# A change to a kernel

A Trainium2 kernel in Tile. Each change is traced through the code before it is run; then its result is given, and at the end why.

## The inputs

From the reference program:

~~~python
D_MODEL = 1024
BATCH = 1
SEQ = 2048
DEPTH = 2
GRID_W = 64
CHUNK = 128
Q_BLOCK = 128
D_A = D_MODEL // 2
H_A = 8
HD_A = D_A // H_A
D_B = D_MODEL // 2
HEAD_DIM = 64
H_B = D_B // HEAD_DIM
KV_HEADS = 2
Q_PER_KV = H_B // KV_HEADS
D_KV = KV_HEADS * HEAD_DIM
ROPE_AXIS_DIM = HEAD_DIM // 2
ROPE_THETA = 10000.0
EPS = 1e-6
SPLITS = (D_A, D_A, D_A, D_B, D_KV, D_KV, D_B)
D_IN = sum(SPLITS)
D_MIX = D_A + D_B
kernel_name = "hybrid_gmlp_axial_gqa_encoder"
_drawn_inputs = setup_inputs
def setup_inputs(seed: int = 0) -> dict:
    key = jax.random.key(seed)
    ks = jax.random.split(key, 12)
    f32 = jnp.float32
    x = jax.random.normal(ks[0], (BATCH, SEQ, D_MODEL), f32)
    w_in = jax.random.normal(ks[1], (DEPTH, D_MODEL, D_IN), f32) * D_MODEL ** -0.5
    w_out = jax.random.normal(ks[2], (DEPTH, D_MIX, D_MODEL), f32) * D_MIX ** -0.5
    pre_g = 1.0 + 0.05 * jax.random.normal(ks[3], (DEPTH, D_MODEL), f32)
    post_g = 1.0 + 0.05 * jax.random.normal(ks[4], (DEPTH, D_MODEL), f32)
    ln_a_g = 1.0 + 0.05 * jax.random.normal(ks[5], (DEPTH, D_A), f32)
    ln_a_b = 0.02 * jax.random.normal(ks[6], (DEPTH, D_A), f32)
    spatial_w = jax.random.normal(ks[7], (DEPTH, H_A, CHUNK, CHUNK), f32) * CHUNK ** -0.5
    spatial_b = 1.0 + 0.05 * jax.random.normal(ks[8], (DEPTH, H_A, CHUNK), f32)
    q_norm_g = 1.0 + 0.05 * jax.random.normal(ks[9], (DEPTH, HEAD_DIM), f32)
    k_norm_g = 1.0 + 0.05 * jax.random.normal(ks[10], (DEPTH, HEAD_DIM), f32)
    return {"x": x, "w_in": w_in, "w_out": w_out, "pre_g": pre_g, "post_g": post_g,
            "ln_a_g": ln_a_g, "ln_a_b": ln_a_b, "spatial_w": spatial_w, "spatial_b": spatial_b,
            "q_norm_g": q_norm_g, "k_norm_g": k_norm_g}
def setup_inputs(seed=0):
    import zlib
    import numpy as np
    out = dict(_drawn_inputs(seed))
    spreads = {}
    factors = {'ln_a_b': 3.579, 'q_norm_g': 8.0, 'k_norm_g': 8.0}
    for name, (base, spread) in spreads.items():
        noise = np.random.default_rng([zlib.crc32(name.encode()), seed]).standard_normal(out[name].shape)
        drawn = base * np.exp(spread * noise) if base else spread * noise
        out[name] = __import__('jax').numpy.asarray(drawn.astype(out[name].dtype))
    for name, factor in factors.items():
        out[name] = (out[name] * factor).astype(out[name].dtype)
    return out
~~~

## The kernel

This version passes the check below. Parts that the changes do not touch are left out, as marked.

~~~python
from contextlib import ExitStack
import concourse.bass as bass
import concourse.tile as tile
from concourse import bass_utils, mybir
from concourse.bass import ds, ts
from concourse.masks import make_identity
from concourse._compat import with_exitstack
F32 = mybir.dt.float32
F32R = mybir.dt.float32r
F16 = mybir.dt.float16
I32 = mybir.dt.int32
AF = mybir.ActivationFunctionType
# ... lines 13 to 15 left out
DRAM = bass.MemoryType.DRAM
P = 128
D = 1024
ND = D // P
GRP = 512
TPG = GRP // P
NH = 8
HD = 64
NKV = 2
EPS = 1e-6
WB = 256
VW = 2 * HD + 2
VN = 2 * HD + 1
C_U, C_VA, C_GA, C_Q, C_K, C_GB = 0, 512, 1024, 1536, 2048, 2304
RSQRT_MAGIC = float(0x5F3759DF)
EXP_SHIFT = 4.1588830833596715
EXP_BITS = 0x7F800000
V_TOP = float(268 << 23)
# ... lines 34 to 39 stand in the diff
    nc = tc.nc
    S = x.shape[1]
# ... lines 42 to 48 stand in the diff
    fp = ctx.enter_context(tc.tile_pool(name="fp", bufs=12))
    rowp = ctx.enter_context(tc.tile_pool(name="rowp", bufs=5))
    lay = ctx.enter_context(tc.tile_pool(name="lay", bufs=1))
    small = ctx.enter_context(tc.tile_pool(name="small", bufs=2))
    psum = ctx.enter_context(tc.tile_pool(name="psum", bufs=1, space=PSUM))
    dram = ctx.enter_context(tc.tile_pool(name="dram", bufs=1, space=DRAM))
    def big_t(shape, name, dt=F32R):
        return big.tile(shape, dt, name=name, tag="big")
    def w_t(shape, name, dt=F32R):
        return wp.tile(shape, dt, name=name, tag="w")
    def f_t(name, n=GRP, dt=F32):
        return fp.tile([P, n], dt, name=name, tag="f")
    def row_t(name, shape=(P, D), dt=F32):
        return rowp.tile(list(shape), dt, name=name, tag="row")
    def ps_t(name):
        return psum.tile([P, GRP], F32, name=name, tag="ps", bufs=8)
# ... lines 65 to 69 left out
            def f(*args, **kw):
                return tc.keep_in_program_order(call(*args, **kw))
            return f
    PE, ACT, DVE, POOL = Pinned(nc.tensor), Pinned(nc.scalar), Pinned(nc.vector), Pinned(nc.gpsimd)
    ident = const.tile([P, P], F32, name="ident")
    make_identity(nc, ident)
# ... lines 76 to 82 stand in the diff
    gb_d = [dram.tile([P, TPG, NH * HD], F32, name=f"gb_d{g}") for g in range(NG)]
    ya_d = [dram.tile([P, ND // 2, GRP], F32, name=f"ya_d{g}") for g in range(NG)]
    yb_d = [dram.tile([P, ND // 2, 2, GRP], F16, name=f"yb_d{g}") for g in range(NG)]
    h_d = [dram.tile([P, D], F32, name=f"h_d{t}") for t in range((HN - 1) * TPG)]
    a_d = [dram.tile([P, D], F32, name=f"a_d{j}") for j in range(TPG)]
    z_d = [dram.tile([P, 4, GRP], F32, name=f"z_d{g}") for g in range(NG)]
    def x_src(l, t):
        return x[0, t * P:(t + 1) * P, :] if l == 0 else xn_d[l - 1][t]
    def x_dst(l, t):
        return out[0, t * P:(t + 1) * P, :] if l == DEPTH - 1 else xn_d[l][t]
    def rsqrt_steps(ms, n, tag, v):
        y = small.tile([P, n], F32, name="rs_y", tag=f"rs_y{tag}")
        t = small.tile([P, n], F32, name="rs_t", tag=f"rs_t{tag}")
        steps = [lambda: v.tensor_scalar(y.bitcast(I32), ms.bitcast(I32), -0.5, RSQRT_MAGIC, ALU.mult, ALU.add)]
        for _ in range(3):
# ... lines 98 to 104 left out
        steps = [lambda: v.tensor_scalar(m, ss[:, 0:1], ss[:, 1:2], eps, ALU.add, ALU.add),
                 lambda: v.tensor_scalar(z.bitcast(I32), m.bitcast(I32), -0.5, RSQRT_MAGIC, ALU.mult, ALU.add)]
# ... lines 107 to 110 left out
    def rsqrt_rows(parts, v, eps=D * EPS):
        z, steps = rsqrt_rows_steps(parts, v, eps)
        for f in steps:
            f()
        return z
# ... lines 116 to 118 left out
        steps = [lambda: v.scalar_tensor_tensor(m, parts[:, :, 0], eps, parts[:, :, 1], ALU.add, ALU.add),
                 lambda: v.tensor_scalar(z.bitcast(I32), m.bitcast(I32), -0.5, RSQRT_MAGIC, ALU.mult, ALU.add)]
# ... lines 121 to 126 left out
        y, steps = rsqrt_steps(ms, n, tag, nc.vector)
# ... lines 128 to 130 left out
    def top_scale(e, total, v, top):
        ei = e.bitcast(I32)
        v.tensor_scalar(ei, total.bitcast(I32), -0.5, RSQRT_MAGIC, ALU.mult, ALU.add)
        v.tensor_scalar(ei, ei, EXP_BITS, None, ALU.bitwise_and)
        v.tensor_scalar(ei, ei, float(97 << 23), top, ALU.max, ALU.min)
    class Obj:
        pass
# ... lines 138 to 142 left out
        def add(self, delay, f):
            self.jobs.append((self.now + delay, f))
            self.jobs.sort(key=lambda j: j[0])
# ... lines 146 to 153 left out
    bg = Background()
    turned = {}
    PASSES = ((0, 0), (0, 1), (1, 0))
    class Project:
        def __init__(self, l):
            self.l = l
            self.g_col = None
        def norm_col(self):
# ... lines 162 to 183 stand in the diff
            self.two_e, self.two_c = self.cols[:, 4:6], self.cols[:, 6:8]
            self.ysq = lay.tile([P, NG, 4], F32, name="ysq")
        def gains(self):
            l = self.l
            self.gain_q = lay.tile([P, 2, HD], F32, name="gain_q")
# ... lines 189 to 195 left out
        def scale_gains(self, v):
# ... lines 197 to 207 left out
            v.tensor_scalar(self.gain_q, self.gain_q, e, HD ** -0.5, ALU.mult, ALU.mult)
        def spatial_weights(self):
            l = self.l
            self.lng = lay.tile([P, 4], F32, name="lng")
# ... lines 212 to 234 stand in the diff
            nc.sync.dma_start(sb, spatial_b[l:l + 1].rearrange("o g i -> o (g i)"))
            for c in range(4):
                def b(c=c):
                    ps = ps_t("pt")
                    PE.matmul(ps[:, 0:2 * P], lnb[:, c * P:(c + 1) * P], wsT[:, 2 * c * P:(2 * c + 2) * P],
# ... lines 240 to 244 left out
        def load_w(self, cols):
            raw = w_t([P, ND, WB], "w_raw", F32)
            self.fill_w(raw, cols)
            return raw
        def fill_w(self, raw, cols):
            n = WB // len(cols)
# ... lines 251 to 257 stand in the diff
            w.e, w.u, w.hu, w.hu2, w.eps = [col[:, 24 + i:25 + i] for i in range(5)]
            def part(i):
                sl = slice(i * ND // 2, (i + 1) * ND // 2)
                if i == 0 and sums:
                    def f():
                        for d in range(sums):
                            junk = f_t("fb")
                            act.activation(junk[:, 0:WB], raw[:, d], AF.Square, scale=self.g_col[:, d:d + 1],
                                           accum_out=col[:, 18 + d:19 + d])
# ... lines 267 to 278 left out
            def scale():
                ps = ps_t("pe")
                PE.matmul(ps[:, 0:1], ones, sq, start=True, stop=True)
                ei = w.e.bitcast(I32)
                dve.tensor_scalar(ei, ps[:, 0:1].bitcast(I32), -0.5, RSQRT_MAGIC, ALU.mult, ALU.add)
# ... lines 284 to 297 stand in the diff
                dve.tensor_scalar(w.hu, inv, 0.5 / NORM_SCALE, None, ALU.mult)
                dve.tensor_scalar(w.hu2, inv, inv, 0.5 / NORM_SCALE ** 2, ALU.mult, ALU.mult)
# ... lines 300 to 308 stand in the diff
                for f in steps[3:]:
                    f()
            bg.add(delay, later)
            return w
        def hT_jobs(self, g):
# ... lines 314 to 324 stand in the diff
                        nc.sync.dma_start(xt[i], src[:, i * GRP:(i + 1) * GRP])
# ... lines 326 to 380 stand in the diff
                ps = ps_t("pp")
            n = 0
            for a, b in PASSES:
                for d in range(ND):
                    PE.matmul(ps[:, c0:c0 + WB], hT[:, a, d, j * P:(j + 1) * P], w.hl[:, b, d, :],
# ... lines 386 to 454 left out
        def do_q(self, g, banks, b, w):
            qrs = self.norm_rope([ps.rearrange("p (t h d) -> p t h d", t=2, d=HD) for ps in banks], 4,
                                 self.rope_rows(g, self.gain_q), w.eps)
            for i, qr in enumerate(qrs):
                def trans(i=i, qr=qr):
# ... lines 460 to 463 left out
                    hi = f_t("fh", dt=F16).rearrange("p (k t) -> p k t", k=2)
                    lo = f_t("fl", dt=F16).rearrange("p (k t) -> p k t", k=2)
                    nc.scalar.copy(hi, ps)
                    nc.vector.tensor_tensor(lo, ps, hi, ALU.subtract)
                    for a, part in enumerate((hi, lo)):
                        for h in range(2):
                            dst = q_d[g][4 * b + h:4 * b + 4:2, a, :, i * 2 * P:(i + 1) * 2 * P]
                            nc.sync.dma_start(dst.rearrange("k d t -> d k t"),
                                              part[h * HD:(h + 1) * HD])
                bg.add(Q_DELAY + 2 * i, trans)
        def va_stats(self, j, v):
            if j == 0:
                self.mv = small.tile([P, TPG, 2], F32, name="mv_v")
# ... lines 477 to 514 stand in the diff
            nc.sync.dma_start(z, z_d[g][:, c, :])
            th = f_t("fa")
            nc.scalar.activation(th, pg, AF.Tanh, scale=w.hu)
# ... lines 518 to 529 left out
        def scale_v(self):
            v32, v16 = self.kv[2:]
# ... lines 532 to 554 left out
                def f():
                    t = slice(4 * i, 4 * i + 4)
                    hi = v16[:, t, :, HD:2 * HD]
                    nc.scalar.activation(hi, v32[:, t], AF.Copy, scale=e)
                    nc.vector.scalar_tensor_tensor(v16[:, t, :, 0:HD], v32[:, t], e, hi, ALU.mult, ALU.subtract)
                    nc.vector.memset(v16[:, t, :, 2 * HD:VW], 1.0)
# ... lines 561 to 566 left out
        def out_scale(self):
# ... lines 568 to 570 left out
                def load(o=o, c=c):
                    o.row = row_t("wo_row")
                    nc.sync.dma_start(o.row, w_out[self.l, c * P:(c + 1) * P, :])
# ... lines 574 to 577 left out
            def add():
                nc.vector.tensor_reduce(self.e, sq, AX.X, ALU.add)
                nc.vector.tensor_scalar(self.e, self.e, W_SPREAD, None, ALU.mult)
            def scale():
                ps = ps_t("pe")
                PE.matmul(ps[:, 0:1], ones, self.e, start=True, stop=True)
                top_scale(self.e, ps[:, 0:1], nc.vector, float(157 << 23))
                self.scaled_out = True
            self.scaled_out = False
            bg.add(WO_DELAY + WO_STEP * ND + 2, add)
            bg.add(WO_DELAY + WO_STEP * ND + 6, scale)
        def run(self, kv, first, last_jobs, first_wo):
            self.kv = kv
            hTs = {0: first}
# ... lines 592 to 615 stand in the diff
            for b in range(2):
                cols[f"gb{b}"] = [C_GB + b * WB]
# ... lines 618 to 628 stand in the diff
                    pg = self.proj_ch(hTs[g], w[name], 0)
                    pu = self.proj_ch(hTs[g], w[name], P)
                    self.do_gate(g, int(name[1]), pg, pu, w[name])
                    return
                if name == "va":
                    vs = []
                    for j in range(TPG):
                        ps = self.proj_tok(hTs[g], j, w["va0"])
                        self.proj_tok(hTs[g], j, w["va1"], ps, WB)
                        v = f_t("fv")
                        for b in range(2):
                            sl = slice(b * WB, (b + 1) * WB)
# ... lines 641 to 647 stand in the diff
                    self.do_kv(g, banks, w[name])
                elif name[0] == "q":
                    self.do_q(g, banks, int(name[1]), w[name])
                else:
                    self.do_gb(g, banks, int(name[2]), w[name])
            order, todo = [], {}
            def before(*fs):
                todo.setdefault(len(order), []).extend(fs)
            def shift(name, nxt):
                before(lambda: split(name, W_DELAY))
                if nxt:
                    before(lambda: load(nxt))
            def calm():
                bg.most = 2
            def spread_two():
                assert self.scaled
                for b in range(2):
                    nc.vector.tensor_scalar(self.two_e[:, b:b + 1], self.two, w[f"gb{b}"].e, None, ALU.mult)
# ... lines 666 to 695 stand in the diff
                order.append(("va", g))
                if 1 <= g < 3:
                    order.append(("g0", g - 1))
            before(lambda: nc.gpsimd.memset(self.kv[1][HD:HD + 2], 1.0))
# ... lines 700 to 706 stand in the diff
            for g in gs:
                order += [("g2", g), ("g3", g)]
            for n, (name, g) in enumerate(order):
# ... lines 710 to 722 left out
    T_DELAY = 9
    VA_DELAY = 13
    LAG = 3
# ... lines 726 to 730 left out
    WS_DELAY = 18
# ... lines 732 to 734 left out
    def attend(l, kv, nxt):
        k_st, k_lo, _, v16 = kv
        wo = []
        pj = layers[l]
# ... lines 739 to 756 left out
        def at(k, f):
            later.setdefault(k, []).append(f)
# ... lines 759 to 785 left out
        def stack_max(u, pe, act, dve):
# ... lines 787 to 790 left out
            for i in range(2):
                rows = small.tile([TPG, P], F16, name="m_rows", bufs=4)
                if i == 0:
                    hi = rows
                    act.activation(rows, ps[0:TPG, 0:P], AF.Copy, bias=EXP_SHIFT)
                else:
                    dve.scalar_tensor_tensor(rows, ps[0:TPG, 0:P], EXP_SHIFT, hi, ALU.add, ALU.subtract)
                nc.sync.dma_start(m_d[qb][h, i].rearrange("(t p) -> t p", p=P), rows)
        def finish(u, k):
            qb, h = units[u]
# ... lines 801 to 820 stand in the diff
                    PE.transpose(pr.py[:, j * P:(j + 1) * P], pr.o[:, j], ident)
            def split():
                y_hi = f_t("y_hi", dt=F16)
                y_lo = f_t("y_lo", dt=F16)
                ACT.copy(y_hi, pr.py)
                DVE.tensor_tensor(y_lo, pr.py, y_hi, ALU.subtract)
                if (qb, h) == units[-1]:
                    last_y.extend([y_hi, y_lo])
                    return
# ... lines 830 to 841 stand in the diff
            at(k + 6, split)
        post_queue = []
# ... lines 844 to 879 left out
                def load(s=s, j=j):
                    load_ya(s, NG - 1, j)
                    s.o = row_t("o_t")
                def mm(n, c, a, b, hf, s=s):
                    def f():
                        if n == 0:
                            s.ps = ps_t("pout")
                        PE.matmul(s.ps, s.y[:, c, a, :], wo[0][:, b, c, hf * GRP:(hf + 1) * GRP],
                                  start=(n == 0), stop=(n == 11))
                    return f
                def evac(hf, s=s, j=j):
                    def f():
                        ACT.copy(s.o[:, hf * GRP:(hf + 1) * GRP], s.ps)
                        if hf == 1:
                            nc.sync.dma_start(a_d[j], s.o)
                    return f
# ... lines 896 to 916 left out
                def load(s=s, j=j):
                    load_ya(s, qb, j)
                    nc.sync.dma_start(s.y[:, 4:ND], yb_d[qb][:, :, :, j * P:(j + 1) * P])
                def begin(s=s, t=t):
                    s.x = row_t("x_r")
                    nc.sync.dma_start(s.x, x_src(l, t))
                    s.o = row_t("o_t")
                    s.ss = small.tile([P, 2], F32, name="ss_o", bufs=4)
                def mm(n, c, a, b, s, hf):
                    def f():
                        if n == 0:
                            s.ps[hf] = ps_t("pout")
                        product(s, s.y[:, c, a, :], c, b, hf, n == 0, n == 3 * ND - 1)
# ... lines 930 to 981 left out
                def f():
                    x = w_t([P, 2, D], "x_w", F32)
                    for k in range(2):
                        tiles[2 * i + k].x = x[:, k]
                        nc.sync.dma_start(x[:, k], x_src(l, qb * TPG + 2 * i + k))
                return f
            def mm(s, hf, n, c, a, b, stop):
                def f():
                    if n == 0:
                        s.ps[hf] = ps_t("pout")
                    product(s, s.y[:, c - 4, a, :], c, b, hf, n == 0, stop)
                return f
            def rest(s, j, hf):
                def f():
                    if j >= held:
                        s.ps[hf] = ps_t("pout")
                    for n, (a, b) in enumerate(PASSES):
                        product(s, last_y[a][:, j * P:(j + 1) * P], ND - 1, b, hf, n == 0 and j >= held, n == 2)
                return f
            def add(s, hf):
                def f():
                    o = s.o[:, hf * GRP:(hf + 1) * GRP]
                    DVE.tensor_tensor(o, s.ps[hf], o, ALU.add)
                return f
            def square(s, hf):
                def f():
                    ACT.activation(s.ps[hf], s.o[:, hf * GRP:(hf + 1) * GRP], AF.Square,
                                   accum_out=s.ss[:, hf:hf + 1])
# ... lines 1010 to 1044 left out
            def add(hf, z):
                sl = slice(hf * GRP, (hf + 1) * GRP)
                DVE.scalar_tensor_tensor(s.o[:, sl], s.o[:, sl], z, s.x[:, sl], ALU.mult, ALU.add)
                if last and nxt is None:
                    nc.sync.dma_start(x_dst(l, t)[:, sl], s.o[:, sl])
# ... lines 1050 to 1060 left out
                    def f():
                        for g in fs:
                            g()
# ... lines 1064 to 1073 left out
                def scale(hf):
                    sl = slice(hf * GRP, (hf + 1) * GRP)
                    return lambda: DVE.tensor_scalar(s.x[:, sl], s.o[:, sl], zh, None, ALU.mult)
# ... lines 1077 to 1095 left out
        steps = TPG * NG
# ... lines 1097 to 1120 left out
        def p_hi(k):
            return his[k % N_HI]
        def p_f(k):
            return fs[:, k % N_F]
        def p_lo(k):
            return los[k % N_LO]
# ... lines 1127 to 1167 left out
        load, last = last_steps()
# ... lines 1169 to 1185 left out
        for k in range(end + 4):
# ... lines 1187 to 1202 left out
            kb = k - 1
# ... lines 1204 to 1212 left out
            kb = k - LAG
            if 0 <= kb < total:
                u, i = kb // NT, kb % NT
# ... lines 1216 to 1233 stand in the diff
                        fill_to = min(k + 16 + NH * NT, total - LAST_0)
                        at(k + 16, lambda qb=units[u][0]: fill.extend(out_steps(qb)))
        assert not later
# ... lines 1237 to 1247 left out
        bg.flush()
        for f in gb_pieces:
            f()
        while post_queue:
# ... lines 1252 to 1292 stand in the diff
        v_t = big_t([P, 2, NT * NKV * HD], "v_st")
        kv.append(v_t.bitcast(F32)[:, 0].rearrange("p (t k d) -> p t k d", t=NT, k=NKV))
        v_h = v_t.bitcast(F16).rearrange("p a n -> p (a n)")[:, 4 * NT * NKV * HD - NT * NKV * VW:]
        kv.append(v_h.rearrange("p (t k d) -> p t k d", t=NT, k=NKV))
        att = attend(l, kv, layers[l + 1] if l + 1 < DEPTH else None)
        layers[l].run(kv, layers[l].first, *next(att))
        for _ in att:
# ... lines 1300 to 1302 left out
def _rope_table(seq):
# ... lines 1304 to 1306 left out
    parts = []
# ... lines 1308 to 1313 left out
def kernel(**inputs):
# ... lines 1315 to 1324 left out
    for name, a in given:
        arrays[f"in_{name}_dram"] = a
        args.append(nc.dram_tensor(f"in_{name}_dram", a.shape, _mybir.dt.from_np(a.dtype), kind="ExternalInput").ap())
    args.append(nc.dram_tensor("out_0_dram", shape, _mybir.dt.float32, kind="ExternalOutput").ap())
# ... lines 1329 to 1332 left out
~~~

## The check

Each version is built for the chip and then run in the instruction-level simulator with its race detector on. The run must end, and the outputs must be finite and agree with the reference within bounds. A version can fail by a data race, a semaphore race, a deadlock, NaN or inf, wrong values, a read of memory that it has not written, or a refusal by the build. The simulator fills memory that was never written with NaN and refuses most reads of bytes that still belong to an earlier tile. Tile gives a tile its slot at its first write; tiles of one tag take their slots in the order in which the code first writes them, while other ready work may be reordered; a deadlock over slots is found when the kernel is built. The race detector takes semaphore waits and drains, with what follows from them, as order. Queue order serves between TensorE's matmuls and transposes, except in the row-tile case below; on another engine it does not order a compute instruction's write after an earlier compute instruction's read, whatever the distance. It also counts as data races, when nothing orders them, two engines on one PSUM bank and 32-partition quadrant, reads included; two matmuls from different row tiles of one tiling mode into one bank and quadrant; and two Pool instructions in which different Q7 cores both read or both write the same 16 partitions, the cores being counted from each operand's start partition. A wait on an engine's compute instruction covers its earlier compute instructions. Most reads of SBUF or PSUM bytes last written under another tensor's name are refused, padding included.

## Change 1, to the kernel above

~~~diff
--- before.py
+++ after.py
@@ -34,6 +34,7 @@
 NORM_SCALE = -8192.0 / D ** 0.5
 W_SPREAD = 2.0 ** -28
 GATE_TOP = 2.0 ** 33.5
+V_SCALE = 2.0 ** 11
 @with_exitstack
 def encoder(ctx: ExitStack, tc, x, w_in, w_out, pre_g, post_g, ln_a_g, ln_a_b,
             spatial_w, spatial_b, q_norm_g, k_norm_g, rope, out):
@@ -42,7 +43,7 @@
     DEPTH = w_in.shape[0]
     NT = S // P
     NG = S // GRP
-    HN = 3
+    HN = 2
     const = ctx.enter_context(tc.tile_pool(name="const", bufs=1))
     big = ctx.enter_context(tc.tile_pool(name="big", bufs=6))
     wp = ctx.enter_context(tc.tile_pool(name="wp", bufs=7))
@@ -76,7 +77,6 @@
     ones = const.tile([P, P], F32, name="ones")
     nc.vector.memset(ones, 1.0)
     ones1 = ones[0:1]
-    ws_d = dram.tile([P, 2, NH * P], F32, name="ws_d")
     xn_d = [[dram.tile([P, D], F32, name=f"xn_{l}_{t}") for t in range(NT)] for l in range(DEPTH - 1)]
     q_d = [dram.tile([NH, 2, HD, GRP], F16, name=f"q_d{g}") for g in range(NG)]
     m_d = [dram.tile([NH, 2, GRP], F16, name=f"m_d{g}") for g in range(NG)]
@@ -162,22 +162,23 @@
             self.g_col = lay.tile([P, ND], F32, name="g_col")
             nc.sync.dma_start(self.g_col, pre_g[self.l].rearrange("(d p) -> p d", p=P))
         def begin(self):
-            self.w_kv, self.w_gb = Obj(), Obj()
+            self.w_first = [Obj(), Obj()]
             self.norm_col()
-            raw = w_t([P, ND, WB], "w_raw", F32)
-            for i in range(2):
-                ds4 = slice(4 * i, 4 * i + 4)
-                nc.sync.dma_start(raw[:, ds4], w_in[self.l, 4 * i * P:(4 * i + 4) * P, C_K:C_K + WB]
-                                  .rearrange("(d p) e -> p d e", p=P))
-            return self.split_steps(self.w_kv, raw, sums=4)
-        def begin_gb(self):
-            return self.split_steps(self.w_gb, self.load_w([C_GB]))
+            steps = []
+            for n, w in enumerate(self.w_first):
+                raw = w_t([P, ND, WB], "w_raw", F32)
+                def load(i, raw=raw, c=C_GB + n * WB):
+                    ds4 = slice(4 * i, 4 * i + 4)
+                    nc.sync.dma_start(raw[:, ds4], w_in[self.l, 4 * i * P:(4 * i + 4) * P, c:c + WB]
+                                      .rearrange("(d p) e -> p d e", p=P))
+                steps.append(([load], self.split_steps(w, raw, sums=4, lo=POOL if n else DVE)))
+            return steps
         def early_steps(self):
-            self.w_kv, self.w_gb = Obj(), Obj()
+            self.w_first = [Obj(), Obj()]
             raw = big_t([P, 2, ND, WB], "w_big", F32)
-            self.fill_w(raw[:, 0], [C_K])
-            self.fill_w(raw[:, 1], [C_GB])
-            return self.split_steps(self.w_kv, raw[:, 0]), self.split_steps(self.w_gb, raw[:, 1])
+            for n in range(2):
+                self.fill_w(raw[:, n], [C_GB + n * WB])
+            return [self.split_steps(w, raw[:, n]) for n, w in enumerate(self.w_first)]
         def columns(self):
             self.cols = lay.tile([P, 8], F32, name="cols")
             self.two, self.c, self.e, self.eps = [self.cols[:, i:i + 1] for i in range(4)]
@@ -212,23 +213,35 @@
             nc.sync.dma_start(self.lng, ln_a_g[l].rearrange("(t p) -> p t", p=P))
             self.zbias = lay.tile([P, 4, P], F32, name="zbias")
             wsT = row_t("wsT")
+            self.ws = row_t("ws", (P, 2, NH * P), F16)
+            sq = small.tile([P, 4], F32, name="ws_sq", bufs=1)
             for hf in range(2):
                 raw = f_t("fa")
                 nc.sync.dma_start(raw.rearrange("p (g j) -> p g j", g=4),
                                   spatial_w[l, 4 * hf:4 * hf + 4].rearrange("g i j -> i g j"))
-                hi = f_t("fh", dt=F32R)
-                lo = f_t("fl", dt=F32R)
-                def t(hf=hf, raw=raw, hi=hi, lo=lo):
+                def t(hf=hf, raw=raw):
                     ps = ps_t("pt")
                     for g in range(4):
                         PE.transpose(ps[:, g * P:(g + 1) * P], raw[:, g * P:(g + 1) * P], ident)
-                    sl = slice(hf * GRP, (hf + 1) * GRP)
-                    nc.scalar.copy(wsT[:, sl], ps)
-                    nc.scalar.copy(hi, wsT[:, sl])
-                    nc.gpsimd.tensor_tensor(lo, wsT[:, sl], hi.bitcast(F32), ALU.subtract)
-                    nc.sync.dma_start(ws_d[:, 0, sl], hi.bitcast(F32))
-                    nc.sync.dma_start(ws_d[:, 1, sl], lo.bitcast(F32))
+                    nc.scalar.copy(wsT[:, hf * GRP:(hf + 1) * GRP], ps)
+                    nc.scalar.activation(raw, raw, AF.Square, accum_out=sq[:, hf:hf + 1])
                 bg.add(WS_DELAY + 2 * hf, t)
+            def scale():
+                nc.vector.tensor_scalar(sq[:, 2:3], sq[:, 0:1], sq[:, 1:2], W_SPREAD, ALU.add, ALU.mult)
+                ps = ps_t("pe")
+                PE.matmul(ps[:, 0:1], ones, sq[:, 2:3], start=True, stop=True)
+                top_scale(sq[:, 2:3], ps[:, 0:1], nc.vector, float(157 << 23))
+                nc.vector.tensor_scalar(sq[:, 3:4].bitcast(I32), sq[:, 2:3].bitcast(I32), -1.0, float(254 << 23),
+                                        ALU.mult, ALU.add)
+                nc.vector.tensor_scalar(self.lng, self.lng, sq[:, 3:4], 1.0 / V_SCALE, ALU.mult, ALU.mult)
+            def split(hf):
+                sl = slice(hf * GRP, (hf + 1) * GRP)
+                nc.scalar.activation(self.ws[:, 0, sl], wsT[:, sl], AF.Copy, scale=sq[:, 2:3])
+                nc.vector.scalar_tensor_tensor(self.ws[:, 1, sl], wsT[:, sl], sq[:, 2:3], self.ws[:, 0, sl],
+                                               ALU.mult, ALU.subtract)
+            bg.add(WS_DELAY + 5, scale)
+            for hf in range(2):
+                bg.add(WS_DELAY + 20 + 4 * hf, lambda hf=hf: split(hf))
             lnb = f_t("fb")
             nc.sync.dma_start(lnb, ln_a_b[l].partition_broadcast(P))
             sb = row_t("sb_row", (1, D))
@@ -251,7 +264,7 @@
             for i, c in enumerate(cols):
                 nc.sync.dma_start(raw[:, :, i * n:(i + 1) * n],
                                   w_in[self.l, :, c:c + n].rearrange("(d p) e -> p d e", p=P))
-        def split_steps(self, w, raw, act=ACT, dve=DVE, sums=0):
+        def split_steps(self, w, raw, act=ACT, dve=DVE, sums=0, lo=None):
             w.ready = False
             col = small.tile([P, 32], F32, name="w_col", bufs=5)
             top, w.eg, sq, inv = col[:, 0:ND], col[:, ND:2 * ND], col[:, 16:17], col[:, 17:18]
@@ -284,14 +297,19 @@
                 dve.tensor_scalar(ei, ei, EXP_BITS, None, ALU.bitwise_and)
                 dve.tensor_scalar(ei, ei, float(87 << 23), float(187 << 23), ALU.max, ALU.min)
                 dve.tensor_scalar(w.eg, self.g_col, w.e, None, ALU.mult)
+            def high(d):
+                if d == 0:
+                    w.hl = w_t([P, 2, ND, WB], "w_hl", F16)
+                act.activation(w.hl[:, 0, d], raw[:, d], AF.Copy, scale=w.eg[:, d:d + 1])
+            def low(d):
+                (lo or dve).scalar_tensor_tensor(w.hl[:, 1, d], raw[:, d], w.eg[:, d:d + 1], w.hl[:, 0, d],
+                                                 ALU.mult, ALU.subtract)
             def piece(d):
                 def f():
-                    if d == 0:
-                        w.hl = w_t([P, 2, ND, WB], "w_hl", F16)
-                    act.activation(w.hl[:, 0, d], raw[:, d], AF.Copy, scale=w.eg[:, d:d + 1])
-                    dve.scalar_tensor_tensor(w.hl[:, 1, d], raw[:, d], w.eg[:, d:d + 1], w.hl[:, 0, d],
-                                             ALU.mult, ALU.subtract)
+                    high(d)
+                    low(d)
                 return f
+            w.high, w.low = high, low
             def rest():
                 dve.tensor_scalar(inv.bitcast(I32), w.e.bitcast(I32), -1.0, float(254 << 23), ALU.mult, ALU.add)
                 dve.tensor_scalar(w.u, inv, 1.0 / NORM_SCALE, None, ALU.mult)
@@ -300,9 +318,9 @@
                 dve.tensor_scalar(w.eps, w.e, w.e, EPS * NORM_SCALE ** 2, ALU.mult, ALU.mult)
                 w.ready = True
             return [part(0), part(1), square, scale] + [piece(d) for d in range(ND)] + [rest]
-        def split_w(self, raw, delay):
+        def split_w(self, raw, delay, pinned):
             w = Obj()
-            steps = self.split_steps(w, raw, nc.scalar, nc.vector)
+            steps = self.split_steps(w, raw, *((ACT, DVE) if pinned else (nc.scalar, nc.vector)))
             for f in steps[:3]:
                 f()
             def later():
@@ -314,11 +332,10 @@
             hT = big_t([P, 2, ND, GRP], "hT", F16)
             xs = [None] * TPG
             done = self.l > 0 and g < HN
-            single = self.l == 0 and g < 2
-            act, dve = (ACT, DVE) if single else (nc.scalar, nc.vector)
+            act, dve = (nc.scalar, nc.vector) if done else (ACT, DVE)
             parts = small.tile([P, TPG, 2], F32, name="ss_x", bufs=2)
             def load(j):
-                if done and g == 1:
+                if done:
                     src = h_d[(g - 1) * TPG + j]
                     xs[j] = xt = [f_t("x_h") for _ in range(2)]
                     for i in range(2):
@@ -326,55 +343,51 @@
                     return
                 row = row_t("x_t")
                 xs[j] = [row[:, 0:GRP], row[:, GRP:D]]
-                nc.sync.dma_start(row, h_d[(g - 1) * TPG + j] if done else x_src(self.l, g * TPG + j))
+                nc.sync.dma_start(row, x_src(self.l, g * TPG + j))
             def squares(j):
                 junk = ps_t("sq")
                 for i in range(2):
                     act.activation(junk, xs[j][i], AF.Square, accum_out=parts[:, j, i:i + 1])
-            def one(j):
+            def scale(j, z):
+                ACT.activation(xs[j][0], xs[j][0], AF.Copy, scale=z)
+                if self.l == 0 and g == 0 and j == 0:
+                    DVE.tensor_scalar(xs[j][1], xs[j][1], z, None, ALU.mult)
+                else:
+                    POOL.tensor_scalar(xs[j][1], xs[j][1], z, None, ALU.mult)
+            def chain(j):
                 z = small.tile([P, 1], F32, name="rs_x", bufs=4)
                 for f in rsqrt_row_steps(parts[:, j], z, "x", DVE):
                     f()
-                if j == 0:
-                    ACT.activation(xs[j][0], xs[j][0], AF.Copy, scale=z)
-                    DVE.tensor_scalar(xs[j][1], xs[j][1], z, None, ALU.mult)
-                else:
-                    ACT.activation(xs[j][0], xs[j][0], AF.Copy, scale=z)
-                    POOL.tensor_scalar(xs[j][1], xs[j][1], z, None, ALU.mult)
+                return z
+            def one(j):
+                scale(j, chain(j))
             def two(j):
                 z = rsqrt_rows(parts[:, j:j + 2], DVE)
                 for n in range(2):
-                    for i in range(2):
-                        POOL.tensor_scalar(xs[j + n][i], xs[j + n][i], z[:, n:n + 1], None, ALU.mult)
-            def prep(j):
-                def f():
-                    load(j)
-                    if done:
-                        return
-                    squares(j)
-                    if j == TPG - 1:
-                        z = rsqrt_rows(parts, nc.vector)
-                        for n in range(TPG):
-                            for i in range(2):
-                                nc.scalar.activation(xs[n][i], xs[n][i], AF.Copy, scale=z[:, n:n + 1])
-                return f
+                    scale(j + n, z[:, n:n + 1])
             def turn(j, q):
                 ps = ps_t("pt").rearrange("p (d t) -> p d t", d=4)
                 for d in range(4):
                     PE.transpose(ps[:, d, :], xs[j][q][:, d * P:(d + 1) * P], ident)
                 return ps
             turned[id(hT)] = set()
-            def split(j, q, ps):
+            def high(j, q, ps):
+                ds4, sl = slice(4 * q, 4 * q + 4), slice(j * P, (j + 1) * P)
+                act.copy(hT[:, 0, ds4, sl], ps)
+            def low(j, q, ps):
+                ds4, sl = slice(4 * q, 4 * q + 4), slice(j * P, (j + 1) * P)
+                dve.tensor_tensor(hT[:, 1, ds4, sl], ps, hT[:, 0, ds4, sl], ALU.subtract)
                 turned[id(hT)].add((j, q))
-                sl = slice(j * P, (j + 1) * P)
-                ds4 = slice(4 * q, 4 * q + 4)
-                act.copy(hT[:, 0, ds4, sl], ps)
-                dve.tensor_tensor(hT[:, 1, ds4, sl], ps, hT[:, 0, ds4, sl], ALU.subtract)
             def trans(j, q):
-                return lambda: split(j, q, turn(j, q))
+                def f():
+                    ps = turn(j, q)
+                    high(j, q, ps)
+                    low(j, q, ps)
+                return f
             jobs = Obj()
-            jobs.load, jobs.squares, jobs.one, jobs.two, jobs.turn, jobs.split = load, squares, one, two, turn, split
-            return hT, [prep(j) for j in range(TPG)], [trans(j, q) for j in range(TPG) for q in range(2)], jobs
+            jobs.load, jobs.squares, jobs.one, jobs.two, jobs.turn, jobs.done = load, squares, one, two, turn, done
+            jobs.high, jobs.low, jobs.scale, jobs.chain = high, low, scale, chain
+            return hT, [trans(j, q) for j in range(TPG) for q in range(2)], jobs
         def proj_tok(self, hT, j, w, ps=None, c0=0):
             assert id(hT) not in turned or {(j, 0), (j, 1)} <= turned[id(hT)]
             if ps is None:
@@ -477,38 +490,36 @@
             st = small.tile([P, 6], F32, name="st_v")
             nc.vector.bn_stats(st, v)
             nc.vector.bn_aggr(self.mv[:, j], st)
-        def do_va(self, g, vs, ws):
+        def do_va(self, g, vs):
             mv = self.mv
             ms = small.tile([P, TPG], F32, name="ms_v")
-            nc.vector.tensor_scalar_add(ms, mv[:, :, 1], EPS)
+            nc.vector.tensor_scalar(ms, mv[:, :, 1], EPS, V_SCALE ** -2, ALU.add, ALU.mult)
             rs = rsqrt(ms, TPG, "v")
             for j, vh in enumerate(vs):
                 nc.vector.tensor_scalar(vh, vh, mv[:, j, 0:1], rs[:, j:j + 1], ALU.subtract, ALU.mult)
                 s = Obj()
                 def split(s=s, vh=vh):
-                    s.hi = f_t("fh", dt=F32R)
-                    s.lo = f_t("fl", dt=F32R)
+                    s.hi = f_t("fh", dt=F16)
+                    s.lo = f_t("fl", dt=F16)
                     nc.scalar.copy(s.hi, vh)
-                    nc.gpsimd.tensor_tensor(s.lo, vh, s.hi.bitcast(F32), ALU.subtract)
-                def mix(c, s=s, j=j):
-                    if c == 0:
-                        s.zt = f_t("fb").rearrange("p (c i) -> p c i", c=4)
-                    pz = ps_t("pt")
-                    cs, gs = slice(c * P, (c + 1) * P), slice(2 * c * P, (2 * c + 2) * P)
-                    PE.matmul(pz[:, 0:WB], s.hi[:, cs], ws[0][:, gs], start=True, stop=False)
-                    PE.matmul(pz[:, 0:WB], s.hi[:, cs], ws[1][:, gs], start=False, stop=False)
-                    PE.matmul(pz[:, 0:WB], s.lo[:, cs], ws[0][:, gs], start=False, stop=True)
-                    for h in range(2):
-                        r = slice(h * HD, (h + 1) * HD)
-                        nc.vector.scalar_tensor_tensor(s.zt[r, c, :], pz[r, h * P:(h + 1) * P],
-                                                       self.lng[r, c:c + 1], self.zbias[r, c, :],
+                    nc.gpsimd.tensor_tensor(s.lo, vh, s.hi, ALU.subtract)
+                def mix(s=s, j=j):
+                    zt = f_t("fb").rearrange("p (c i) -> p c i", c=4)
+                    pz = ps_t("pt").rearrange("p (c i) -> p c i", c=4)
+                    parts = (s.hi, s.lo)
+                    for c in range(4):
+                        for n, (a, b) in enumerate(PASSES):
+                            for h in range(2):
+                                e = (2 * c + h) * HD
+                                PE.matmul(pz[h * HD:(h + 1) * HD, c], parts[a][:, e:e + HD],
+                                          self.ws[:, b, 2 * e:2 * e + P], start=n == 0, stop=n == 2)
+                    for c in range(4):
+                        nc.vector.scalar_tensor_tensor(zt[:, c], pz[:, c], self.lng[:, c:c + 1], self.zbias[:, c],
                                                        ALU.mult, ALU.add)
-                    if c == 3:
-                        nc.sync.dma_start(z_d[g][:, :, j * P:(j + 1) * P], s.zt)
-                        self.mixed[g] += 1
+                    nc.sync.dma_start(z_d[g][:, :, j * P:(j + 1) * P], zt)
+                    self.mixed[g] += 1
                 bg.add(1 + 5 * j, split)
-                for c in range(4):
-                    bg.add(VA_DELAY + 5 * j + c, lambda c=c, mix=mix: mix(c))
+                bg.add(VA_DELAY + 5 * j, mix)
         def do_gate(self, g, c, pg, pu, w):
             assert self.mixed[g] == TPG
             z = f_t("fb")
@@ -592,24 +603,28 @@
             gs = list(range(NG))
             left = {}
             def start(g):
-                hTs[g], preps, trans, jobs = self.hT_jobs(g)
+                hTs[g], trans, jobs = self.hT_jobs(g)
                 left[g] = list(trans)
                 def one():
                     if left[g]:
                         left[g].pop(0)()
-                if self.l == 0 and g == 1:
-                    for j in range(TPG):
-                        bg.add((0, 3, 7, 10)[j], lambda j=j: jobs.load(j))
-                        bg.add((11, 12, 15, 16)[j], lambda j=j: jobs.squares(j))
-                    for j in range(0, TPG, 2):
-                        bg.add(12 + 2 * j, lambda j=j: jobs.two(j))
+                early = self.l == 0 and g == 1
+                for j in range(TPG):
+                    if early:
+                        bg.add((0, 1, 2, 6)[j], lambda j=j: jobs.load(j))
+                    else:
+                        jobs.load(j)
+                if jobs.done:
                     for m in range(len(trans)):
-                        bg.add((16, 17, 17, 18, 20, 21, 22, 23)[m], one)
+                        bg.add(T_DELAY + 3 * m // 2, one)
                     return
-                for j, f in enumerate(preps):
-                    f()
+                k = 4 if early else 0
+                for j in range(TPG):
+                    bg.add(k + (5, 6, 9, 10)[j], lambda j=j: jobs.squares(j))
+                for j in range(0, TPG, 2):
+                    bg.add(k + 7 + 2 * j, lambda j=j: jobs.two(j))
                 for m in range(len(trans)):
-                    bg.add(T_DELAY + 3 * m // 2, one)
+                    bg.add(k + (11, 12, 13, 14, 16, 17, 18, 19)[m], one)
             self.columns()
             self.mixed = [0] * NG
             cols = {"kv": [C_K], "va0": [C_VA], "va1": [C_VA + WB]}
@@ -618,11 +633,11 @@
                 cols[f"q{b}"] = [C_Q + b * WB]
             for c in range(4):
                 cols[f"g{c}"] = [C_GA + c * P, C_U + c * P]
-            w, raws = {"kv": self.w_kv, "gb0": self.w_gb}, {}
+            w, raws = {"gb0": self.w_first[0], "gb1": self.w_first[1]}, {}
             def load(name):
                 raws[name] = self.load_w(cols[name])
             def split(name, delay):
-                w[name] = self.split_w(raws.pop(name), delay)
+                w[name] = self.split_w(raws.pop(name), delay, self.l == 0 and name in ("kv", "q0"))
             def block(name, g):
                 assert all(w[n].ready for n in (("va0", "va1") if name == "va" else (name,)))
                 if name[0] == "g" and name[1] != "b":
@@ -641,7 +656,7 @@
                             nc.scalar.activation(v[:, sl], ps[:, sl], AF.Copy, scale=w[f"va{b}"].u)
                         vs.append(v)
                         self.va_stats(j, v)
-                    self.do_va(g, vs, ws)
+                    self.do_va(g, vs)
                     return
                 banks = self.banked(hTs[g], w[name])
                 if name == "kv":
@@ -666,30 +681,27 @@
             def finish_trans(g):
                 while left[g]:
                     left[g].pop(0)()
-            ws = []
-            def load_ws():
-                ws.extend(row_t("ws", dt=F32R) for _ in range(2))
-                for i in range(2):
-                    nc.sync.dma_start(ws[i].bitcast(F32), ws_d[:, i])
             for g in gs:
-                if g == 0 and self.l > 0:
-                    before(lambda: load("q0"))
                 if g > 0:
-                    shift(*(("q0", "gb1"), ("gb1", "va0"), ("va0", "va1"))[g - 1])
+                    shift(*(("kv", "q0"), ("q0", "va0"), ("va0", "va1"))[g - 1])
                     before(lambda g=g: finish_trans(g))
+                if g == 1:
+                    before(calm)
                 if g + 1 < NG:
                     before(lambda g=g: start(g + 1))
-                order += [("kv", g), ("gb0", g)]
-                if g == 0 and self.l == 0:
-                    before(lambda: load("q0"))
-                if g == 1:
-                    before(calm)
-            before(self.spatial_weights, self.scale_v)
+                if g == 0:
+                    if self.l == 0:
+                        before(lambda: bg.add(8, lambda: (load("kv"), self.gains())))
+                        before(lambda: bg.add(20, lambda: self.scale_gains(DVE)))
+                    else:
+                        before(lambda: load("kv"))
+                order += [("gb0", g), ("gb1", g)]
+            before(self.spatial_weights)
             for g in gs:
                 if g % 2 == 0:
                     shift(*(("va1", "g0"), ("g0", "q1"))[g // 2])
-                order += [("q0", g), ("gb1", g)]
-            before(load_ws, spread_two)
+                order += [("kv", g), ("q0", g)]
+            before(self.scale_v)
             for g in gs:
                 if g % 2 == 0:
                     shift(*(("q1", "g1"), ("g1", "g2"))[g // 2])
@@ -700,7 +712,7 @@
             order += [("q1", 0), ("g0", 2), ("q1", 1), ("g0", 3)]
             shift("g2", "g3")
             order += [("q1", 2)]
-            before(last_jobs, self.out_scale)
+            before(spread_two, last_jobs, self.out_scale)
             order += [("g1", 0), ("q1", 3)]
             shift("g3", None)
             order += [("g1", 1), ("g1", 2), ("g1", 3)]
@@ -801,20 +813,16 @@
             side = h % 2
             s, pr = state[u], pairs[u // 2]
             r = slice(side * HD, (side + 1) * HD)
-            def evac():
+            def gate():
                 if side == 0:
                     pr.o = f_t("o_pair").rearrange("p (t e) -> p t e", t=TPG)
                 s.rd = small.tile([P, TPG], F32, name="rden")
-                for b, js in s.banks:
-                    ACT.copy(pr.o[:, js, r], b[:, :, 0:HD])
-                    DVE.tensor_scalar(s.rd[:, js], b[:, :, 2 * HD], pj.two_c[:, h // 4:h // 4 + 1], None, ALU.mult)
-                    DVE.tensor_tensor(pr.o[:, js, r], b[:, :, HD:2 * HD], pr.o[:, js, r], ALU.add)
-            def gate():
+                DVE.tensor_scalar(s.rd, s.av[:, :, HD], pj.two_c[:, h // 4:h // 4 + 1], None, ALU.mult)
                 DVE.reciprocal(s.rd, s.rd)
                 gv = pr.gb[:, :, r]
                 DVE.tensor_tensor(gv, gv, s.rd.unsqueeze(2).broadcast_to([P, TPG, HD]), ALU.mult)
             def mul():
-                DVE.tensor_tensor(pr.o[:, :, r], pr.o[:, :, r], pr.gb[:, :, r], ALU.mult)
+                DVE.tensor_tensor(pr.o[:, :, r], s.av[:, :, 0:HD], pr.gb[:, :, r], ALU.mult)
             def trans():
                 pr.py = ps_t("py")
                 for j in range(TPG):
@@ -830,12 +838,11 @@
                 nc.sync.dma_start(yb_d[qb][:, h // 2, 0], y_hi)
                 nc.sync.dma_start(yb_d[qb][:, h // 2, 1], y_lo)
             if u + 1 == len(units):
-                for n, f in ((0, evac), (1, gate), (1, mul), (2, trans), (2, split)):
+                for n, f in ((0, gate), (0, mul), (1, trans), (1, split)):
                     at(k + n, f)
                 return
-            at(k, evac)
-            at(k + 2, gate)
-            at(k + 3, mul)
+            at(k, gate)
+            at(k + 1, mul)
             if side == 0:
                 return
             at(k + 5, trans)
@@ -1216,18 +1223,15 @@
                 s = state[u]
                 kv = units[u][1] // (NH // NKV)
                 if i == 0:
-                    s.banks = []
-                    for b in range(2):
-                        po = ps_t("po")[:, 0:2 * VN].rearrange("p (t e) -> p t e", e=VN)
-                        s.banks.append((po, slice(2 * b, 2 * b + 2)))
-                    s.av = [po[:, t] for po, _ in s.banks for t in range(2)]
+                    s.av = ps_t("po")[:, 0:TPG * (HD + 1)].rearrange("p (t e) -> p t e", e=HD + 1)
+                v_hi, v_lo = v16[:, i, kv, HD:VN], v16[:, i, kv, 0:HD]
                 for j in range(TPG):
-                    js = slice(j * P, (j + 1) * P)
-                    first = i == 0 and j % 2 == 0
-                    PE.matmul(s.av[j], p_hi(kb)[:, js], v16[:, i, kv, 0:VN], start=first, stop=False,
-                              skip_group_check=True)
-                    PE.matmul(s.av[j][:, HD:VN], p_lo(kb)[:, js], v16[:, i, kv, HD:VN], start=False,
-                              stop=i == NT - 1, skip_group_check=True)
+                    lhs = p_hi(kb)[:, j * P:(j + 1) * P]
+                    PE.matmul(s.av[:, j], lhs, v_hi, start=i == 0 and j == 0, stop=False, skip_group_check=True)
+                    PE.matmul(s.av[:, j, 0:HD], lhs, v_lo, start=False, stop=False, skip_group_check=True)
+                for j in range(TPG):
+                    lhs = p_lo(kb)[:, j * P:(j + 1) * P]
+                    PE.matmul(s.av[:, j], lhs, v_hi, start=False, stop=i == NT - 1, skip_group_check=True)
                 if i == NT - 1:
                     finish(u, k + 1)
                     if units[u][1] == NH - 1 and u + 1 < len(units):
@@ -1252,41 +1256,47 @@
             post_queue.pop(0)()
         for n, steps in enumerate(late_posts):
             for m, f in enumerate(steps):
-                bg.add(3 + 5 * n + m, f)
+                bg.add(1 + 3 * n + min(m, 2), f)
     layers = [Project(l) for l in range(DEPTH)]
     pj = layers[0]
-    pj.first, _, trans, jobs = pj.hT_jobs(0)
+    pj.first, trans, jobs = pj.hT_jobs(0)
     jobs.load(0)
-    kv_steps = pj.begin()
+    (loads, steps), (loads2, steps2) = pj.begin()
+    loads[0](0)
+    loads[0](1)
     for j in range(1, TPG):
         jobs.load(j)
-    pj.gains()
-    gb_steps = pj.begin_gb()
+    loads2[0](0)
+    loads2[0](1)
     jobs.squares(0)
-    kv_steps[0]()
+    steps[0]()
     jobs.one(0)
-    kv_steps[1]()
+    steps[1]()
     jobs.squares(1)
-    kv_steps[2]()
+    steps[2]()
     banks = [jobs.turn(0, 0)]
-    kv_steps[3]()
+    steps[3]()
     banks.append(jobs.turn(0, 1))
     for q in range(2):
-        jobs.split(0, q, banks[q])
-        for f in kv_steps[4 + 4 * q:8 + 4 * q]:
-            f()
-        if q == 0:
-            jobs.one(1)
-    kv_steps[12]()
-    jobs.squares(2)
-    jobs.one(2)
-    bg.add(3, lambda: jobs.squares(3))
-    bg.add(4, lambda: jobs.one(3))
+        jobs.high(0, q, banks[q])
+    z = jobs.chain(1)
+    w = pj.w_first[0]
+    for d in range(ND):
+        w.high(d)
+        if d == 3:
+            jobs.scale(1, z)
+    for d in range(ND):
+        w.low(d)
+    steps[12]()
+    for q in range(2):
+        jobs.low(0, q, banks[q])
     for m, f in enumerate(trans[2:]):
-        bg.add((2, 2, 5, 5, 8, 8)[m], f)
-    bg.add(3, lambda: pj.scale_gains(DVE))
-    for n, f in enumerate(gb_steps):
-        bg.add(6 + n // 2, f)
+        bg.add((1, 1, 5, 5, 8, 8)[m], f)
+    for j in range(2, TPG):
+        bg.add(j, lambda j=j: jobs.squares(j))
+        bg.add(j, lambda j=j: jobs.one(j))
+    for n, f in enumerate(steps2):
+        bg.add((3, 4, 5, 7, 8, 8, 8, 9, 9, 10, 10, 11, 11)[n], f)
     for l in range(DEPTH):
         k_t = big_t([P, 2, NKV, S], "k_t", F16)
         kv = [k_t[:, 0], k_t[:, 1]]
~~~

### Trace

1. Diff in order.
 - `V_SCALE`, and `HN = 2`: `h_d` shrinks to 4 tiles. `ws_d` is removed.
 - `begin`, `early_steps`: first weights become gb0 and gb1.
 - `spatial_weights`: `self.ws` is F16 in tag "row"; new `ws_sq`; `lng` is scaled.
 - `split_steps`: `high`/`low`, with `lo` possibly POOL. `split_w` gains `pinned`.
 - `hT_jobs`: load, squares, scale, turn regrouped.
 - `do_va`: F16 operands, one PSUM bank per token tile, column halves.
 - `run`: new block order; `spread_two` moves from before va to after `("q1", 2)`.
 - `finish`/`attend`: one "po" bank instead of two.
 - Start-up and late-post delays change.

2. `HN = 2`. `done = self.l > 0 and g < HN` now holds for g = 0, 1. For g = 1, `src = h_d[(g - 1) * TPG + j]` gives indices 0 to 3, inside the 4 tiles. For g = 2 the load takes `x_src`, as the squares path needs. The writers of `h_d` are left out.

3. Spatial weights, values. The sum of squares is about 8·128·128/128 = 1024. Times 2^-28 that is 2^-18, so `top_scale` gives about 2^9, below the cap 2^30. Weights near 0.09 become about 45; the bound is sqrt(total)·e, about 2^14, which fits F16. The inverse `-1.0 * e + (254 << 23)` works on multiples of 2^23, exact in fp32. `lng` is multiplied by the inverse and by 2^-11, and `ms` carries 2^-22, so `rs` carries 2^11. A normalised v is at most sqrt(511) = 22.6, times 2048 is 46,300, below 65,504. The scales cancel.

4. `mix`. For c = 1, h = 1: e = 192, lhsT columns 192:256, rhs 384:512, which is head 3; output partitions 64:128, bank columns 128:256. `start=n == 0` for h = 0 clears quadrants 0 and 1, for h = 1 quadrants 2 and 3. The Trainium skill's PSUM page says groups in different quadrants are independent and that clearing touches bits, not data. Group c = 0 is complete before c = 1 clears. K is 128 in both, so no row tiles differ. Sound.

5. `s.av`. One bank holds 4 × 65 = 260 fp32, under 512. `start` is set only for i = 0, j = 0. At j = 1 the first `v_hi` matmul finds clear bits and overwrites columns 65:130. `v_lo` adds to 0:64, then `p_lo` adds. v16 columns: lo 0:64, hi 64:128, ones 128; `HD:VN` is hi plus ones, 65 wide. Column 64 of each group is the denominator, read by `s.av[:, :, HD]`. Matches. `mul` reads one PSUM operand only.

6. Start-up. `split_steps` returns 4 + 8 + 1 = 13 entries; the delay tuple has 13, and `steps[12]` is `rest`. `high(0)` allocates `w.hl` before any `low`. Turned sets: `low(0, q)` precedes the first projection. Old delays 2, 5, 8 become 1, 5, 8, no later. The transposes at 1 follow `jobs.scale(1, z)`. Fine.

7. Tag "w", 7 slots. At the end of section one: gb0, gb1, kv, q0 split, va0 raw, va1 raw, va0 split = 7. It fits, and gb0 and gb1 then free their `hl` tiles after `("gb1", 3)`.

8. Does the same hold for `w_col`? `col = small.tile([P, 32], F32, name="w_col", bufs=5)`, and `w.e` is a slice of it: `col[:, 24 + i:25 + i]`. `spread_two` reads `w[f"gb{b}"].e`, now after `("q1", 2)`. Columns are first written in this order: gb0, gb1, kv, q0, va0, va1, g0, q1, g1, g2, g3. Slots of gb0 and gb1 cannot be released until `spread_two` has read them. That leaves three for everything in between.

9. The sixth column, va1. `shift("va1", "g0")` stands before `("kv", 0)`. Its first three steps write the new `col` (unpinned, so they may be delayed). Holders then are gb0, gb1 (until `spread_two`), kv (until the evacuation of `("kv", 3)`), q0 (until `("q0", 3)`) and va0 (until `("va", 3)`). The earliest release is kv's, after seven blocks: kv0, q0 0, kv1, q0 1, kv2, q0 2, kv3.

10. Can va1's steps simply slide past that? `later` runs `scale`, which issues `PE.matmul(ps[:, 0:1], ones, sq, start=True, stop=True)` with `sq = col[:, 16:17]`. `PE` is `Pinned(nc.tensor)`, whose calls go through `tc.keep_in_program_order`. The projection matmuls are pinned PE too. So if this matmul is placed before `("kv", 3)`, it waits for the slot, the slot waits for the kv readers, and these wait for PE matmuls behind it.

11. Where does W_DELAY place it? Its value is left out, but the code bounds it. The kv split is issued before `("gb0", 1)` with the same delay, and `assert all(w[n].ready ...)` at `("kv", 0)` needs it finished six blocks later: gb0 1, gb1 1, gb0 2, gb1 2, gb0 3, gb1 3. These have the size of kv and q0 blocks. So W_DELAY is under about six blocks, while va1's matmul would have to come seven blocks late. The cycle closes for any delay that satisfies the assertion, short of heavy background backlog.

12. Was the passing order subject to the same? There kv (first column) was finished before va1's split, giving va1 a slot. g0, split before ("q0", 2), could take gb0's column once `spread_two`, which is unpinned, had read it. So the model agrees with a passing version. The move of kv is what changes the count.

13. Next, q1's split before `("va", 0)`: gb0, gb1, va0, va1, g0 hold all five. Of va0, va1 and g0, the first release is after ("va", 3), with va 0 to 3 and g0 0 and 1 in between. A second cycle of the same kind, longer than the first, closes only if the unpinned `spread_two` cannot run earlier.

14. Other places. `POOL.scalar_tensor_tensor` has SBUF operands only, all from partition 0; the Trainium skill does not say whether GpSimd refuses it, a small residual doubt. `ws` split at 18 + 24 = 42 ticks lies within the eight kv/q0 blocks before va. `spread_two` finds `self.scaled` set by the much earlier `scale_v`.

15. Weighing: arithmetic, PSUM use and start-up hold. The fault is the five-slot `w_col` tag: gb0 and gb1 columns are kept alive to `spread_two` while pinned TensorE matmuls need new columns. It should be met when the build allocates slots, as a deadlock. The main uncertainty is the unseen delay and backlog.

Verdict before the run: it deadlocks (chance of passing: 12 in 100).

### Result

The version was refused by the build.

~~~text
ValueError: I-420: Engine Pool is invalid for TensorScalarPtr instruction. Must be DVE. A scalar_tensor_tensor runs only on the Vector engine (DVE), and the compiler refuses the program. Use nc.vector.scalar_tensor_tensor
  line 150, in tick: self.jobs.pop(0)[1]()
  line 310, in f: low(d)
  line 305, in low: (lo or dve).scalar_tensor_tensor(w.hl[:, 1, d], raw[:, d], w.eg[:, d:d + 1], w.hl[:, 0, d],
  line 72, in f: return tc.keep_in_program_order(call(*args, **kw))
~~~

## Trying a fix

The build refuses TensorScalarPtr on engine Pool: a scalar_tensor_tensor runs only on DVE. Step 14 held this as a residual doubt, while its verdict rested on another fault. In `begin`, `lo=POOL if n else DVE` hands Pool to the second weight, n = 1, and `low(d)` calls `(lo or dve).scalar_tensor_tensor`. At start-up the first weight's `w.low(d)` takes DVE and is accepted. The entries of `steps2` run as background jobs; the fifth, `piece(0)`, reaches `low` through `tick`, which is the printed chain. A repair can put that instruction on DVE. Leaving out `lo` in `begin` does so, because `lo or dve` then yields the pinned DVE for both weights. Every other printed scalar_tensor_tensor call names the vector engine or uses `v` or `dve`; Pool otherwise gets tensor_scalar and tensor_tensor.

~~~diff
--- before.py
+++ after.py
@@ -172,5 +172,5 @@
                     nc.sync.dma_start(raw[:, ds4], w_in[self.l, 4 * i * P:(4 * i + 4) * P, c:c + WB]
                                       .rearrange("(d p) e -> p d e", p=P))
-                steps.append(([load], self.split_steps(w, raw, sums=4, lo=POOL if n else DVE)))
+                steps.append(([load], self.split_steps(w, raw, sums=4)))
             return steps
         def early_steps(self):
~~~

Both first weights now form their low halves with an instruction form that the passing kernel used on DVE, so this refusal should go. No space or value changes. The build stopped while the code was being issued, before slots were settled, so the cycle over `w_col` from steps 8 to 13 may show next: `gb0` and `gb1` keep two of five columns until `spread_two`, and the matmul for `va1` is pinned. That risk weighs heavily against a pass. Chance of passing: 22 in 100.

The patched version deadlocked.

~~~text
DeadlockException: Deadlock detected!
Tile g_col_7045 (needed by I-7046, InstDMACopy from kernel.py::163) is waiting for a slot of tag 'g_col' (without tag= or offset=, a tile's tag is its name) of pool 'lay' (bufs=1); all of that tag's slots are held by g_col_140.
Tile gain_k_13184 (needed by I-13185, InstDMACopy from kernel.py::192) is waiting for a slot of tag 'gain_k' (without tag= or offset=, a tile's tag is its name) of pool 'lay' (bufs=1); all of that tag's slots are held by gain_k_436.
Tile gain_q_13183 (needed by I-13188, InstDMACopy from kernel.py::192) is waiting for a slot of tag 'gain_q' (without tag= or offset=, a tile's tag is its name) of pool 'lay' (bufs=1); all of that tag's slots are held by gain_q_435.
[cut]
~~~

### A second try, on top of the first

The Pool refusal is gone, and a second fault that it hid now shows. The message is cut, and the printed waits name only tag `lay`: layer 1's `g_col`, `gain_k` and `gain_q` wait for layer 0's. Those are likely consequences: if `gain_k_436` is read by the kv blocks, layer 0 stopped before finishing these. Steps 8 to 11 give the likely root. `w_col` has five slots; when `va1` asks for the sixth column, `gb0`, `gb1`, `kv`, `q0` and `va0` hold all five. The pinned `scale` matmul of `va1` then stands before the projections of `("kv", 3)`, whose readers must free a slot. The moved `spread_two` keeps `gb0` and `gb1` only for `.e`. Copying both `.e` into `two_e` before `("kv", 0)` frees two columns with no more memory; two further slots would need space that the printed lines cannot total.

~~~diff
--- before.py
+++ after.py
@@ -678,5 +678,8 @@
                 assert self.scaled
                 for b in range(2):
-                    nc.vector.tensor_scalar(self.two_e[:, b:b + 1], self.two, w[f"gb{b}"].e, None, ALU.mult)
+                    nc.vector.tensor_scalar(self.two_e[:, b:b + 1], self.two_e[:, b:b + 1], self.two, None, ALU.mult)
+            def keep_e():
+                for b in range(2):
+                    nc.vector.tensor_copy(self.two_e[:, b:b + 1], w[f"gb{b}"].e)
             def finish_trans(g):
                 while left[g]:
@@ -697,5 +700,5 @@
                         before(lambda: load("kv"))
                 order += [("gb0", g), ("gb1", g)]
-            before(self.spatial_weights)
+            before(keep_e, self.spatial_weights)
             for g in gs:
                 if g % 2 == 0:
~~~

After the copy, `va1` finds three columns held: `kv`, `q0` and `va0`. With `g0` the count reaches five; `q1` then takes a slot after `kv` and `q0` have ended, so neither cycle of steps 9 and 13 closes. The product in `two_e` is the same. New risks are an earlier first write of `cols`, which in layer 1 waits for layer 0's readers, a left-out write over `two_e`, and another deadlock behind the cut message. A pass is somewhat likelier than not. Chance of passing: 62 in 100.

The patched version passed the check.

Passing with the copy added, after the second run's deadlock, fits a cycle over `w_col`; the printed waits do not name that tag, so the cycle is inferred, and neither the stop at `va1` nor the one at `q1` was seen alone. Nothing ran on a chip. The patch cures both faults for the check but gives up `gb1`'s low halves on Pool. Raising `bufs=5` was untried. "name only tag `lay`" is false: `lay` is the pool. "Pool otherwise gets tensor_scalar and tensor_tensor" omits `nc.gpsimd.memset`. Try 2 guessed at left-out readers.

## Why change 1 failed

The rule that this instruction runs on the Vector engine alone comes from the message. Before the change `dve` stood there, being `DVE` or `nc.vector`, and that choice protected the line.

The second fault has its own rule: a tile holds its slot until its last use is done, and TensorE's instructions, all pinned here, keep program order. A pinned matmul that needs a slot must therefore not stand before the pinned work that frees it. In the kernel before the change, kv came first and `scale_v`, whose result `spread_two` needs, stood before ("q0", 0), so the columns were freed in time.

On a chip. The build refuses this version, so no program exists and nothing reaches a chip.

The trace in hindsight. Step 14 went wrong. It met the very call, checked memories and start partitions, and left the engine's right to the instruction as "a small residual doubt". The kernel hints at the answer: the printed Pool calls are `tensor_scalar`, `tensor_tensor` and `memset`, while the removed line used `dve`. Step 6 counted the 13 steps but did not follow `lo` into them. Step 3 made the scale twice too large: the magic constant puts the result just under 2^9 and the exponent mask leaves 2^8, so weights near 0.09 become about 23 and the bound is about 2^13; its conclusion that they fit F16 holds.

Step 15 was wrong to say that the start-up holds, since the refused call is one of its queued steps. It also ranked wrongly: a refusal at the call comes before any slot is allocated.

A deadlock came second, most likely the cycle of steps 8 to 11: it stayed hidden in the first run, showed once the refusal was gone, and went away in the patched version, where `spread_two` no longer reads the `gb0` and `gb1` columns. The later cycle of step 13 stays unproved, as no run reached it by itself.

To carry over. When a change lets an existing instruction run on another engine through a parameter, check that engine against that instruction kind before tracing slots or values. In this builder `scalar_tensor_tensor` belongs to the Vector engine alone, and the refusal comes at the call, ahead of any slot deadlock. When a reader moves later, recount the slots that its tile keeps.
